# A change to a kernel

A Trainium2 kernel in raw Bass. Each change is traced through the code before it is run; then its result is given, and at the end why.

## The inputs

From the reference program:

~~~python
D_MODEL = 1024
BATCH = 1
SEQ = 256
DEPTH = 2
HEAD_DIM = 64
ROT_DIM = HEAD_DIM // 4
ROPE_THETA = 500000.0
NORM_EPS = 1e-6
MIX_WIDTH = D_MODEL
S5_WIDTH = MIX_WIDTH // 2
S5_GROUP = 16
S5_GROUPS = S5_WIDTH // S5_GROUP
S5_STATE = 64
MOBA_WIDTH = MIX_WIDTH - S5_WIDTH
MOBA_HEADS = MOBA_WIDTH // HEAD_DIM
MOBA_BLOCK = 256
MOBA_TOPK = 3
MOBA_QCHUNK = 32
EVEN_SPLITS = (S5_WIDTH, MOBA_WIDTH, MOBA_WIDTH, MOBA_WIDTH)
EVEN_PROJ = sum(EVEN_SPLITS)
RWKV_WIDTH = MIX_WIDTH // 2
RWKV_HEADS = RWKV_WIDTH // HEAD_DIM
RWKV_W_LORA = 64
RWKV_A_LORA = 64
RWKV_G_LORA = 128
RWKV_GN_EPS = 64e-5
RWKV_SPLITS = (RWKV_WIDTH, RWKV_WIDTH, RWKV_WIDTH, RWKV_W_LORA, RWKV_A_LORA, RWKV_G_LORA)
RWKV_PROJ = sum(RWKV_SPLITS)
DSA_WIDTH = MIX_WIDTH - RWKV_WIDTH
DSA_HEADS = DSA_WIDTH // HEAD_DIM
DSA_IDX_HEADS = 4
DSA_IDX_DIM = HEAD_DIM
DSA_TOPK = 256
DSA_QBLOCK = 128
DSA_SPLITS = (DSA_WIDTH, HEAD_DIM, HEAD_DIM, DSA_IDX_HEADS * DSA_IDX_DIM, DSA_IDX_DIM, DSA_IDX_HEADS)
~~~

The reference program's inputs, by name, type and shape:

~~~text
x: float32 [1, 256, 1024]
e_norm_mix: float32 [1, 1024]
e_w_in: float32 [1, 1024, 2048]
s5_a_re: float32 [1, 32, 64]
s5_a_im: float32 [1, 32, 64]
s5_log_dt: float32 [1, 32]
s5_b_re: float32 [1, 32, 64, 16]
s5_b_im: float32 [1, 32, 64, 16]
s5_c_re: float32 [1, 32, 16, 64]
s5_c_im: float32 [1, 32, 16, 64]
s5_d: float32 [1, 512]
s5_glu_w: float32 [1, 512, 512]
s5_glu_b: float32 [1, 512]
e_w_out: float32 [1, 1024, 1024]
e_norm_ffn: float32 [1, 1024]
ffn_w_gate: float32 [1, 1024, 2816]
ffn_w_up: float32 [1, 1024, 2816]
ffn_w_down: float32 [1, 2816, 1024]
o_norm_mix: float32 [1, 1024]
o_w_in: float32 [1, 1024, 2756]
rwkv_mu: float32 [1, 1792]
rwkv_w0: float32 [1, 512]
rwkv_w_up: float32 [1, 64, 512]
rwkv_a0: float32 [1, 512]
rwkv_a_up: float32 [1, 64, 512]
rwkv_g_up: float32 [1, 128, 512]
rwkv_k_k: float32 [1, 512]
rwkv_k_a: float32 [1, 512]
rwkv_r_k: float32 [1, 8, 64]
rwkv_ln_w: float32 [1, 512]
rwkv_ln_b: float32 [1, 512]
o_w_out: float32 [1, 1024, 1024]
o_norm_ffn: float32 [1, 1024]
moe_router: float32 [1, 1024, 8]
moe_w_gate: float32 [1, 8, 1024, 3584]
moe_w_up: float32 [1, 8, 1024, 3584]
moe_w_down: float32 [1, 8, 3584, 1024]
final_norm: float32 [1024]
~~~

## The kernel

This version passes the check below. Parts that the changes do not touch are left out, as marked.

~~~python
import math
from contextlib import ExitStack
import numpy as np
import concourse.bass as bass
from concourse import mybir
D, T, P = 1024, 256, 128
KD, NT = D // P, T // P
HD, HEADS = 64, 8
MW = HEADS * HD
KM = MW // P
G5, C5, N5 = 32, 16, 64
R5, LC = G5 // 2, 4
N4 = T // LC
FFN, FFE, NE = 2816, 3584, 8
FB = 512
# ... lines 16 to 24 left out
SLOTS = 7
# ... lines 26 to 115 left out
def trunk(nc, a, consts_dram, out):
    f32, i32 = mybir.dt.float32, mybir.dt.int32
    ALU, ACT, AX = mybir.AluOpType, mybir.ActivationFunctionType, mybir.AxisListType.X
    ADD, SUB, MUL = ALU.add, ALU.subtract, ALU.mult
    v, act_, pe_ = nc.vector, nc.scalar, nc.tensor
# ... lines 121 to 124 left out
    def sem(name):
        if name not in sems:
            sems[name] = ctx.enter_context(nc.semaphore(name))
        return sems[name]
    STEPS = {"s5_prep": ["s5_raw", "pcol_first", "s5_angle", "s5p_ready", "sq0_summed", "s5_turns", "s5_powers", "s5_b", "u_scaled", "s5_gt",
                         "frac_ready", "h_ready", "s5_states", "out_hi0", "out_hi1", "glu_raw"],
# ... lines 131 to 140 stand in the diff
    f32r = mybir.dt.float32r
    spans = [("ring", PAIR_SLOTS * KD * FB), ("ring2", (SLOTS - PAIR_SLOTS) * KD * FB), ("arena", ARENA), ("yT", KD * T)]
    with ExitStack() as views:
        ring_r, ring2_r, arena_r, yT_r = (views.enter_context(nc.sbuf_tensor(n + "_r", [P, w], f32r)) for n, w in spans)
    ring, ring2, arena, yT_flat = (sb(n, w) for n, w in spans)
# ... lines 146 to 149 left out
    xnT = sb("xnT", KD * T)[:, :].rearrange("p (k t) -> p k t", k=KD)
    yT = yT_flat[:, :].rearrange("p (k t) -> p k t", k=KD)
    pcol = sb("pcol", NVEC)
    bank = [ctx.enter_context(nc.psum_tensor(f"bank{i}", [P, 512], f32)) for i in range(8)]
    def C(name):
        o, n = coff[name]
        return con[:, o:o + n]
    def col(name, i):
        return pcol[:, VOFF[name] + i:VOFF[name] + i + 1]
    def carve(base, start, sizes):
        got, at = {}, start
        for name, n in sizes:
            got[name] = base[:, at:at + n]
            at += n
        return got, at
    def slot(s, w=KD * FB):
        buf, at = (ring, s) if s < PAIR_SLOTS else (ring2, s - PAIR_SLOTS)
        return buf[:, at * KD * FB:at * KD * FB + w]
# ... lines 168 to 215 left out
    NFFN = 7
    NODD, NOUT = ([n for n in range(NB0) if nblocks[n][0] == name][0] for name in ("o_w_in", "o_w_out"))
    NH0 = 2 * (NOUT - NFFN)
    slot_sem = [sem(f"slot{i}_loaded") for i in range(SLOTS)]
    slot_of = [n if n < NFFN else 3 + (n - NFFN) % 4 for n in range(NB0)]
    loads_of = [slot_of[:n + 1].count(slot_of[n]) for n in range(NB0)]
# ... lines 222 to 224 left out
    used_when += [(sem("lo_done" if n < NWHOLE else "pair_used"), 2 * (n - NFFN) + 2) for n in range(NFFN, NOUT)]
# ... lines 226 to 228 left out
    H_ODD = 2 * (NODD - NFFN)
# ... lines 230 to 232 left out
    def odd_ready(p):
# ... lines 234 to 236 left out
        return sem("pair_used"), H_ODD + 2 * q + 2
    def shift_place(i):
        return 0 if i == 6 else i + 1
    def pair(h, w=2048):
# ... lines 241 to 264 left out
    def flat(ap):
        return ap.rearrange("p a b -> p (a b)")
# ... lines 267 to 271 left out
    L1, end = carve(arena, 0, L1_LAYOUT)
# ... lines 273 to 275 left out
    sc, end = carve(ring, 0, [("Em", KM * T), ("KK", KM * T), ("A", KM * T), ("T", MW), ("Z", MW),
                              ("lw", KM * T), ("L", KM * T), ("tmp", KM * T), ("U", MW), ("S", MW // 2), ("Slam", MW // 2)])
    assert end <= 2 * KD * FB
    after_attention, end = carve(arena, 14 * T, [("TT", MW), ("Vt", MW), ("Kt", MW), ("Bt", MW), ("At", MW), ("GV", MW),
# ... lines 280 to 286 stand in the diff
    Vd = L1["Vd"].rearrange("p (t c) -> p t c", t=NT)
    wi = L1["wi"].rearrange("p (t c) -> p t c", t=NT)
    md = L1["md"].rearrange("p (t c) -> p t c", t=NT)
    relu = L1["relu"].rearrange("p (h c) -> p h c", h=4)
    st8 = L1["st8"].rearrange("p (a h) -> p a h", a=4)
    lw, Lc, Em, KK, Ag, tmp4, rk = (x.rearrange("p (k t) -> p k t", k=KM) for x in (
        sc["lw"], sc["L"], sc["Em"], sc["KK"], sc["A"], sc["tmp"], L1["rk"]))
# ... lines 294 to 307 stand in the diff
    bon = L1["bon"].rearrange("p (t h) -> p t h", t=NT)
    Sc, Slam = (sc[n].rearrange("p (f n) -> p f n", f=KM) for n in ("S", "Slam"))
    y_rest = ring2_r[:, 3 * KD * FB:3 * KD * FB + KM * T].rearrange("p (k t) -> p k t", k=KM)
    y_rounded = yT_r[:, 0:KM * T].rearrange("p (k t) -> p k t", k=KM)
    def odd_out_parts(b):
        o = (slot_of[NOUT + b] - PAIR_SLOTS) * KD * FB
        return pair(2)[b], ring2_r[:, o:o + 2048]
# ... lines 315 to 358 left out
    lg, e1, e2, t16, sel, gate, rank = (MO[n].rearrange("p (t e) -> p t e", t=NT) for n in (
# ... lines 360 to 367 left out
    for c_ in range(NWC):
# ... lines 369 to 375 left out
    def expert_place(it, j):
        s = EXPERT_SLOTS[j % SLOTS]
        return slot(s), slot_sem[s], 16 * (NEB // SLOTS) * it + 16 * (slot_of.count(s) + j // SLOTS + 1)
# ... lines 379 to 386 left out
    UNITS = KM * NT
# ... lines 388 to 393 left out
    def _(sp):
        s5_in = sem("s5_loaded")
        def s5_eigenvalues():
            for i, name in enumerate(["s5_a_re", "s5_a_im"]):
                sp.dma_start(small[i], a[name][0].rearrange("(r s) p -> r (s p)", s=2)).then_inc(sem("s5_a_loaded"), 16)
            sp.dma_start(small[2][:, 0:2], a["s5_log_dt"][0].rearrange("(r s) -> r s", s=2)).then_inc(
# ... lines 400 to 405 left out
        def s5_outputs():
            for m, name in enumerate(["s5_c_re", "s5_c_im"]):
                sp.dma_start(Craw[:, m], a[name][0].rearrange("(k g) c p -> (g c) k p", k=4)).then_inc(
# ... lines 409 to 412 left out
        sp.dma_start(con[:, 0:NHEAD], consts_dram[:, 0:NHEAD]).then_inc(sem("consts_loaded"), 16)
# ... lines 414 to 416 left out
        sp.dma_start(pre["vecs"][0:rows, :], a[gain][0].rearrange("(n p) -> n p", p=P)).then_inc(sem("s5_a_loaded"), 16)
        x_columns(1).then_inc(sem("x_in_Y_out"), 16)
        for n, (name, c, w) in enumerate(nblocks):
            if n == 0:
                sp.dma_start(view(0)[:, 0:4, :], src_of(name, c, w)[:, 0:4, :]).then_inc(sem("w0_first"), 16)
                sp.dma_start(view(0)[:, 4:KD, :], src_of(name, c, w)[:, 4:KD, :]).then_inc(slot_sem[0], 16)
                sp.dma_start(con[:, NHEAD:NFIRST], consts_dram[:, NHEAD:NFIRST]).then_inc(sem("more_consts_loaded"), 16)
                s5_inputs()
                continue
            if n == 2:
                s5_outputs()
                sp.dma_start(con[:, NFIRST:], consts_dram[:, NFIRST:]).then_inc(sem("all_consts_loaded"), 16)
            if n in (5, 6):
                sp.wait_ge(*step("s5_states"))
                sp.wait_ge(*step("K_done"))
            if loads_of[n] > 1:
                sp.wait_ge(*used_when[max(m for m in range(n) if slot_of[m] == slot_of[n])])
            sp.dma_start(view(n), src_of(name, c, w)).then_inc(slot_sem[slot_of[n]], 16)
        def load_block(e, j):
# ... lines 436 to 445 left out
            sp.dma_start(w.rearrange("p (k n) -> p k n", k=src.shape[1]), src).then_inc(loaded, 16)
        def load_expert(it, e):
            for j in range(NEB):
                sp.wait_ge(sem("block_used"), NEB * it + j - SLOTS + 1)
# ... lines 450 to 456 stand in the diff
        for j in (3, 4, 5, 6):
            sp.wait_ge(*used_when[NOUT + min(j - 3, 1)])
            load_block(0, j)
        for j in range(SLOTS, NEB):
            sp.wait_ge(sem("block_used"), j - SLOTS + 1)
# ... lines 462 to 464 left out
        sp.wait_ge(*step("work_ready"))
# ... lines 466 to 469 left out
        for t in range(NT):
            for i in range(2):
                half_d = slice(D // 2 * i, D // 2 * i + D // 2)
                sp.wait_ge(sem("y_final"), 2 * t + i + 1)
                sp.dma_start(out[0, t * P:t * P + P, half_d], htok[:, t, half_d]).then_inc(sem("out_stored"), 16)
        sp.wait_ge(sem("out_stored"), 16 * NT * 2)
    @block.gpsimd
    def _(pool):
        pl = nc.gpsimd
        chain = [0]
        def link(ins):
            chain[0] += 1
            ins.then_inc(sem("pool_chain"), 1)
            pool.wait_ge(sem("pool_chain"), chain[0])
        pl.memset(pre["Bz"], 0.0).then_inc(step("s5_zero")[0], 1)
        pool.wait_ge(*step("tilde_done"))
# ... lines 486 to 493 left out
        for t in range(NT):
            pool.wait_ge(sem("mk_raw"), t + 1)
            pool.wait_ge(sem("T_ready"), 2 * t + 2)
            mk = tile_of[t]["MK"].rearrange("p (h x) -> p h x", h=HEADS)
            pl.tensor_tensor(mk, mk, pair_mask[:, None, :].to_broadcast([P, HEADS, P]), MUL).then_inc(
                sem("mk_ready"), 1)
        pool.wait_ge(*step("sparse0_copied"))
        pl.tensor_tensor(hT[:, :, 0:P], hT[:, :, 0:P], sparse_out.rearrange("p (k n) -> p k n", k=KD), ADD).then_inc(
            step("sparse_added")[0], 1)
        pool.wait_ge(*step("bon_copied"))
        for t in range(NT):
            own = tile_of[t]
            pool.wait_ge(sem("gate_copied"), t + 1)
            pl.tensor_tensor(own["P1"], L1["lnw"], own["gs"], MUL).then_inc(step(f"p1_ready{t}")[0], 1)
            P2 = own["P2"].rearrange("p (h n) -> p h n", h=HEADS)
            link(pl.tensor_tensor(P2, own["Vt"].rearrange("p (h n) -> p h n", h=HEADS),
                                  bon[:, t, :, None].to_broadcast([P, HEADS, HD]), MUL))
            link(pl.tensor_tensor(own["P2"], own["P2"], L1["lnb"], ADD))
            pl.tensor_tensor(own["P2"], own["P2"], own["gs"], MUL).then_inc(step(f"p2_ready{t}")[0], 1)
# ... lines 513 to 537 left out
    def _(act):
# ... lines 539 to 548 left out
        def link(ins):
            chain[0] += 1
            ins.then_inc(sem("act_chain"), 1)
# ... lines 552 to 568 left out
        for i in range(4):
            act_.activation(flat(xnT[:, 2 * i:2 * i + 2, :]), flat(hT[:, 2 * i:2 * i + 2, :]), ACT.Square).then_inc(
# ... lines 571 to 674 left out
                act.wait_ge(sem("pair_used"), h - 2)
# ... lines 676 to 697 left out
        def split_xn(m, i):
            act.wait_ge(sem("xn_done"), 2 * m + i + 1)
            act.wait_ge(sem("pair_used"), FIRST_HALF[m] + i + 1)
            act_.activation(flat(XHI[m][:, 4 * i:4 * i + 4, :]), flat(xnT[:, 4 * i:4 * i + 4, :]), ACT.Copy).then_inc(
# ... lines 702 to 712 left out
        for h in range(3, 2 * len(ffn_steps) + 3):
            kind, c = ffn_steps[(h - 4) // 2] if h >= 4 and h % 2 == 0 else ("", 0)
            if kind == "gate":
                w = min(FB, FFN - c * FB) // P
                act.wait_ge(sem("pair_used"), h - 2)
# ... lines 718 to 726 left out
            if kind == "up":
                w = min(FB, FFN - c * FB) // P
                act.wait_ge(sem("hprod_done"), c + 1)
                if c >= 2:
                    act.wait_ge(sem("pair_used"), 2 * ffn_steps.index(("down", c - 2)) + 2)
# ... lines 732 to 759 left out
        def odd_attention(u):
            attention(u, UNITS, p0, L1["pT"], lambda w: yT[:, KM + w % KM, w // KM * P:w // KM * P + P])
# ... lines 762 to 764 left out
        act_.activation(shf[0:64, 12, :], shf[0:64, 12, :], ACT.Tanh).then_inc(sem("lora_in"), 1)
        act_.activation(shf[:, 13, :], shf[:, 13, :], ACT.Sigmoid).then_inc(sem("lora_in"), 1)
# ... lines 767 to 779 left out
        for dst, name in ((L1["lnw"], "rwkv_ln_w"), (L1["lnb"], "rwkv_ln_b")):
            act.dma_start(dst, a[name][0:1, :].to_broadcast([P, MW])).then_inc(sem("lora_loaded"), 16)
# ... lines 782 to 786 left out
        act.wait_ge(*step("kk_raw"))
        act_.activation(flat(tmp4), flat(KK), ACT.Square).then_inc(step("kk_sq")[0], 1)
        act.wait_ge(*step("kk_ss"))
        act_.activation(L1["st8"][:, 0:16], bank[3][:, 0:16], ACT.Sqrt).then_inc(step("kk_norm")[0], 1)
        act.wait_ge(*step("L_done"))
        act_.activation(flat(Em), flat(Lc), ACT.Exp, scale=-DECAY)
        act_.activation(flat(Lc), flat(Lc), ACT.Exp, scale=DECAY)
        act_.activation(flat(lw), flat(lw), ACT.Exp, scale=DECAY).then_inc(step("exps_done")[0], 1)
# ... lines 795 to 797 left out
        def kk_wide():
            act.wait_ge(*step("kk_inv"))
            act_.activation(sc["tmp"].rearrange("p (i d) -> p i d", d=HD),
                            L1["st8"][:, 0:16][:, :, None].to_broadcast([P, 16, HD]), ACT.Copy).then_inc(
                step("kk_wide")[0], 1)
        def sparse_copy():
            act.wait_ge(*step("sparse0_done"))
            act.wait_ge(sem("shifted"), 7)
# ... lines 806 to 828 stand in the diff
                last = act_.activation(MK[t][:, :, j, :, :], bank[4 + j][:, :].rearrange("p (f m n) -> p f m n", f=KM, m=2),
                                       ACT.Copy)
            last.then_inc(sem("mk_raw"), 1)
        def token_copy(t, i):
            act.wait_ge(sem("tok_T"), 4 * t + i + 1)
            act_.activation(tile_of[t][("Vt", "Kt", "Bt", "At")[i]], bank[6 + i % 2][:, :], ACT.Copy).then_inc(
                sem("tok_copied"), 1)
        def state_reader_copy(t):
            act.wait_ge(*step(f"WT{t}"))
            for ci in range(2):
                act_.activation(WT[t][:, ci], bank[ci][:, 0:T].rearrange("p (f n) -> p f n", f=KM), ACT.Copy).then_inc(
                    sem("WT_copied"), 1)
        def update_copy(c):
            t, R = c // 2, slice(CHUNK * (c % 2), CHUNK * (c % 2) + CHUNK)
            act.wait_ge(*((sem("U_done"), c) if c else (sem("U0_done"), 1)))
            act_.activation(sc["U"][R, 0:T], Ubank[t][0][R, :], ACT.Copy).then_inc(sem("U_copied"), 1)
        def group_std(t):
            act.wait_ge(sem("ya_done"), t + 1)
            act_.activation(sc["yb"], sc["ya"], ACT.Square).then_inc(sem("ya_squared"), 1)
            act.wait_ge(sem("gn_var"), t + 1)
# ... lines 849 to 854 stand in the diff
        token_copy(1, 0)
# ... lines 856 to 873 stand in the diff
        update_copy(3)
        group_std(0)
        yc_copy(0)
# ... lines 877 to 911 left out
        def y_main(n):
# ... lines 913 to 921 left out
            act_.activation(MO["Y"][0:CAP, FB:FB + FM], bank[5][0:CAP, 0:FM], ACT.Copy).then_inc(sem("Y_copied"), 1)
# ... lines 923 to 959 left out
        for t in range(NT):
            first, second, rest = (MO["m12"][:, o + t:o + t + 1] for o in (4, 8, 6))
# ... lines 962 to 967 left out
            act_.activation(MO["m12"][:, 10 + t:11 + t], second, ACT.Sqrt, scale=1.0 / D, bias=rest).then_inc(
                sem("final_rms"), 1)
    @block.vector
    def _(dve):
        chain = [0]
        def link(ins):
            chain[0] += 1
            ins.then_inc(sem("dve_chain"), 1)
# ... lines 976 to 989 left out
        def add_squares(n, i, sq=xnT):
            dve.wait_ge(sem("sq_done"), 4 * n + i + 1)
            ins = v.tensor_tensor(flat(sq[:, 0:2, :]), flat(sq[:, 0:2, :]), flat(sq[:, 2 * i:2 * i + 2, :]), ADD)
            if i == 3:
                ins.then_inc(step(f"sq{n}_summed")[0], 1)
# ... lines 995 to 1252 left out
                dve.wait_ge(sem("pair_used"), h - 2)
# ... lines 1254 to 1270 left out
                dve.wait_ge(sem("pair_used"), 2)
# ... lines 1272 to 1274 left out
        def first_odd_lo(x):
# ... lines 1276 to 1278 left out
            c_ = slice(x * 1024, x * 1024 + 1024)
# ... lines 1280 to 1309 left out
            link(v.tensor_tensor(L1["diff"].rearrange("p (k t) -> p k t", k=2), x[:, :, 0:T], x[:, :, 1:T + 1], SUB))
            for k in range(2):
                last = v.scalar_tensor_tensor(shf[:, 2 * i + k, :], L1["diff"][:, k * T:k * T + T],
                                              col("rwkv_mu", 2 * i + k), x[:, k, 1:T + 1], MUL, ADD)
            last.then_inc(sem("shifted"), 1)
        def odd_copy(p):
            dve.wait_ge(*odd_ready(p))
            b, i = bank[ODD_BANKS[p]], ODD_PAIRS[p]
            if i < 7:
                ins = by_rstd(raw[:, shift_place(i) % 2, :, 1:T + 1], b)
            elif i < 10:
                ins = by_rstd(draw[:, 2 * i - 14:2 * i - 12, :], b)
            else:
                v.tensor_tensor(draw[:, 6, :], b[:, 0:T], rstd[:, :], MUL)
                ins = v.tensor_tensor(draw[0:HD + 4, 7, :], b[0:HD + 4, T:2 * T], rstd[0:HD + 4, :], MUL)
# ... lines 1325 to 1347 left out
        def index_scores(t):
# ... lines 1349 to 1353 left out
            for h in range(1, 4):
                ins = v.scalar_tensor_tensor(acc, relu[:, h, 0:nk], wi[:, t, h:h + 1], acc, MUL, ADD)
                if h < 3:
                    link(ins)
                else:
                    ins.then_inc(sem("acc_done"), 1)
# ... lines 1360 to 1382 left out
        def rwkv_decay():
# ... lines 1384 to 1386 left out
            v.tensor_tensor(flat(lw), flat(Lc), flat(lw), SUB).then_inc(step("L_done")[0], 1)
        def rwkv_kk():
# ... lines 1389 to 1391 left out
            last.then_inc(step("kk_raw")[0], 1)
        def rwkv_kk_inverse():
            dve.wait_ge(*step("kk_norm"))
            kn = L1["st8"][:, 0:16]
            link(v.tensor_scalar(kn, kn, 1e-12, None, ALU.max))
            v.reciprocal(kn, kn).then_inc(step("kk_inv")[0], 1)
# ... lines 1398 to 1403 left out
        def rwkv_bonus():
# ... lines 1405 to 1408 left out
            dve.sem_inc(step("rk_done")[0], 1)
        def rwkv_scaled():
            dve.wait_ge(*step("exps_done"))
# ... lines 1412 to 1414 left out
        def rwkv_kk_unit(i):
            dve.wait_ge(*step("kk_back"))
# ... lines 1417 to 1421 left out
        def rwkv_tilde(i):
            f = slice(2 * i, 2 * i + 2)
            v.tensor_tensor(flat(Ag[:, f]), flat(Ag[:, f]), flat(Em[:, f]), MUL)
            v.scalar_tensor_tensor(AR[:, f, 0, :], KK[:, f, :], -1.0, lw[:, f, :], MUL, MUL).then_inc(
# ... lines 1426 to 1452 left out
        for u in range(UNITS + 1):
            if u < UNITS:
                scores(u, UNITS, p0, lambda u: md[:, u // KM, :])
            if u == 0:
                dve.wait_ge(sem("sc_read"), UNITS + 1)
            if u:
                normalise(u - 1, UNITS, p0)
            behind_scores(u)
        dve.wait_ge(*step("tilde_done"))
        pair_mask = con[:, coff["before"][0]:coff["before"][0] + P]
        def y_rests(t):
            if not t:
# ... lines 1465 to 1471 stand in the diff
            hi, lo = odd_out_parts(b)
            return v.tensor_tensor(lo[:, o], slot(s)[:, o], hi[:, o].bitcast(f32), SUB)
        def triangles(t, hh):
            own = tile_of[t]
            T4, TT4 = (own[n].rearrange("p (f j n) -> p f j n", f=KM, j=2) for n in ("T", "TT"))
            MB4 = own["MB"].rearrange("p (f j x) -> p f j x", f=KM, j=2)
# ... lines 1478 to 1487 left out
            last.then_inc(sem("A_copied"), 1)
            dve.wait_ge(sem("A_copied"), 2 * t + hh + 1)
# ... lines 1490 to 1492 left out
        def level_z(t, n):
            dve.wait_ge(sem(f"Z_done{t}"), n + 1)
            v.tensor_tensor(Zm[t], bank[2 * t][:, :].rearrange("p (h n) -> p h n", h=HEADS),
                            C(f"level{LEVELS[n + 1]}")[:, None, :].to_broadcast([P, HEADS, CHUNK]), MUL).then_inc(
                sem(f"Z_copied{t}"), 1)
        def level_t(t, n):
            own = tile_of[t]
            dve.wait_ge(sem(f"TZ_done{t}"), n + 1)
            if n < 4:
                v.tensor_tensor(own["T"], own["T"], bank[2 * t][:, :], ADD)
            v.tensor_tensor(own["TT"], own["TT"], bank[2 * t + 1][:, :], ADD).then_inc(sem(f"TT_ready{t}"), 1)
        def update_copy(c):
            t, R = c // 2, slice(CHUNK * (c % 2), CHUNK * (c % 2) + CHUNK)
            dve.wait_ge(*((sem("U_done"), c) if c else (sem("U0_done"), 1)))
            v.tensor_copy(sc["U"][R, T:2 * T], Ubank[t][1][R, :]).then_inc(sem("U1_copied"), 1)
        def next_state(c):
# ... lines 1509 to 1512 left out
            else:
                v.tensor_copy(Sc, ds).then_inc(sem("S_ready"), 1)
            if c < NCH - 2:
# ... lines 1516 to 1522 stand in the diff
                last = v.tensor_reduce(st_j[:, 0, j, :], Ybank[t][j].rearrange("p (f n) -> p f n", f=KM), AX, ADD)
            link(last)
            link(v.tensor_scalar(st8[:, 0, :], st8[:, 0, :], -1.0 / HD, None, MUL))
        def group_centre(t):
            for j in range(2):
                last = v.tensor_tensor(ya4[:, :, j, :], Ybank[t][j].rearrange("p (f n) -> p f n", f=KM),
                                       st_j[:, 0, j, :][:, :, None].to_broadcast([P, KM, HD]), ADD)
            last.then_inc(sem("ya_done"), 1)
# ... lines 1531 to 1550 stand in the diff
        level_t(0, 0)
        for n in range(1, 5):
            level_z(0, n)
            level_z(1, n - 1)
            level_t(0, n)
            level_t(1, n - 1)
# ... lines 1557 to 1584 stand in the diff
            if i == 3:
                ins.then_inc(step("hsq_summed")[0], 1)
            else:
                link(ins)
# ... lines 1589 to 1813 left out
    def _(pe):
# ... lines 1815 to 1817 left out
        ident = C("ident")
# ... lines 1819 to 1836 left out
        def keep_warm(b, n):
            for _ in range(n):
                pe_.matmul(b[:, 0:2 * P], ident, con[:, 0:2 * P], start=True, stop=True)
# ... lines 1840 to 2067 left out
        def gate_products():
            loaded(4)
            pe.wait_ge(sem("gelu_done"), 1)
            for m in range(KM):
                for k in range(KM):
                    last = pe_.matmul(half(bank[m // 2], m), view(4)[:, k, m * P:m * P + P], yT[:, k, :],
                                      start=(k == 0), stop=(k == KM - 1))
                if m % 2:
                    last.then_inc(sem("z_done"), 1)
# ... lines 2077 to 2104 left out
        def split_half(n, x, b, x_ready, first_bank_done=None, between=None):
# ... lines 2106 to 2111 left out
            for i in range(-(-cols // P)):
                c_ = slice(i * P, min(i * P + P, cols))
# ... lines 2114 to 2121 left out
            last.then_inc(sem("pair_used"), 1)
        def first_odd_half():
            xhi, xlo = XHI[2], XLOS[2]
            hi, lo = half_parts(NODD, 0)
            for kp in range(2):
# ... lines 2127 to 2131 left out
                for i in range(4):
                    c_ = slice(i * P, i * P + P)
# ... lines 2134 to 2138 left out
            last.then_inc(sem("pair_used"), 1)
        def ffn_down_last(c, n):
# ... lines 2141 to 2144 left out
            for i in range(KD):
                c_ = slice(i * P, i * P + P)
# ... lines 2147 to 2154 left out
            last.then_inc(sem("pair_used"), 2)
        def ffn_down(c, n):
# ... lines 2157 to 2160 left out
            for x in range(2):
                pe.wait_ge(sem("lo_done"), 2 * (n - NFFN) + x + 1)
                hi, lo = half_parts(n, x)
                for i in range(KD):
                    for j in range(w // 2):
                        c_, jj = slice(i * P, i * P + P), x * (w // 2) + j
# ... lines 2167 to 2169 left out
                last.then_inc(sem("pair_used"), 1)
# ... lines 2171 to 2188 left out
        pe.wait_ge(sem("pair_used"), 2 * len(ffn_steps))
        pe.sem_inc(sem("into_h"), 1)
        def whole_half(n, x, b, first_bank_done):
# ... lines 2192 to 2200 left out
            last.then_inc(sem("pair_used"), 1)
# ... lines 2202 to 2222 left out
        for t in range(NT):
            pe_.transpose(bank[2][:, T * t:T * t + P], draw[:, 4, t * P:t * P + P], ident)
            pe_.transpose(bank[2][:, T * t + P:T * t + P + HD + 4], draw[0:HD + 4, 7, t * P:t * P + P],
                          ident[0:HD + 4, 0:HD + 4]).then_inc(sem("kv_T"), 1)
# ... lines 2227 to 2251 left out
        def project_sparse(w):
# ... lines 2253 to 2258 left out
            pe.wait_ge(sem("o_copied"), UNITS + w + 1)
# ... lines 2260 to 2264 left out
            if w == KM - 1:
                last.then_inc(step("sparse0_done")[0], 1)
        def project_sparse_late(tiles):
            for i in tiles:
                for k in range(KM, KD):
                    pe_.matmul(half(bank[2 + i // 2], i)[:, P:2 * P], view(NOUT + i // 4)[:, k, (i % 4) * P:(i % 4) * P + P],
                               yT[:, k, P:2 * P], start=(k == KM and i % 2 == 0), stop=False, skip_group_check=True)
        ROWS = [slice(CHUNK * i, CHUNK * i + CHUNK) for i in range(2)]
        ACROSS = ROWS[::-1]
        def kk_squares():
            pe.wait_ge(sem("odd_copied"), 9)
            pe.wait_ge(*step("kk_sq"))
# ... lines 2277 to 2280 left out
            last.then_inc(step("kk_ss")[0], 1)
        def kk_turn_back():
            pe.wait_ge(*step("kk_wide"))
# ... lines 2284 to 2288 left out
            last.then_inc(step("kk_back")[0], 1)
# ... lines 2290 to 2307 left out
        def key_products(t):
            for f in range(KM):
                for j, ci, R, rows, cs_ in each_tile(t):
                    last = pe_.matmul(bank[4 + j][R, P * f:P * f + P], shf[rows, 4 + f, cs_], AR[rows, f, :, cs_],
                                      start=True, stop=True)
# ... lines 2313 to 2327 stand in the diff
        pe.wait_ge(sem("odd_rope"), 5)
        index_products(0)
        low_rank(0)
# ... lines 2331 to 2336 left out
        for u in range(UNITS + 2):
            attention(u, UNITS, lambda f, j: draw[HD * j:HD * j + HD, f, :],
                      lambda f, j: L1["kd"][HD * j:HD * j + HD, :],
                      lambda kt, h: Vd[:, kt, :], L1["pT"], dsa_first, between=lambda: in_between(u))
            if u == 0:
                pe.wait_ge(sem("odd_copied"), 7)
# ... lines 2343 to 2356 stand in the diff
        def jcol(f, j):
            return slice(T * j + f * HD, T * j + f * HD + HD)
        def turn_to_tokens(t, i):
            tc = slice(t * P, t * P + P)
            if i == 1:
                pe.wait_ge(sem("kb_scaled"), 4 * t + 4)
            if i >= 2:
# ... lines 2364 to 2370 stand in the diff
                if i < 3:
                    last = pe_.transpose(bank[6 + i % 2][:, k * P:k * P + P], src[:, k, tc], ident)
                else:
                    for ci in range(2):
                        cs_ = slice(t * P + CHUNK * ci, t * P + CHUNK * ci + CHUNK)
                        last = pe_.matmul(bank[7][ACROSS[ci], k * P:k * P + P], src[:, k, cs_], ident,
                                          start=True, stop=True)
            last.then_inc(sem("tok_T"), 1)
# ... lines 2379 to 2388 left out
        def level_t(t, n):
            pe.wait_ge(sem(f"Z_copied{t}"), n + 1)
            for h in range(HEADS):
                xc = slice(CHUNK * h, CHUNK * h + CHUNK)
                if n < 4:
                    for R, A in zip(ROWS, ACROSS):
                        pe_.matmul(bank[2 * t][R, xc], TT[t][A, h, :], Zm[t][A, h, :], start=True, stop=True)
# ... lines 2396 to 2409 stand in the diff
            pe.wait_ge(sem("tok_copied"), 7 + t)
            for f in range(KM):
                for j in range(2):
                    for R, A in zip(ROWS, ACROSS):
# ... lines 2414 to 2423 stand in the diff
                pe.wait_ge(sem("S_ready"), 2)
            for f in range(KM):
                for ci, A in enumerate(ACROSS):
                    for j in range(2):
                        last = pe_.matmul(bank[ci][ROWS[j], HD * f:HD * f + HD], tile_of[t]["At"][A, hcol(f, j)],
# ... lines 2429 to 2436 stand in the diff
                pe.wait_ge(sem("U1_copied"), 2)
            for f in range(KM):
                for j in range(2):
                    for R, A in zip(ROWS, ACROSS):
                        pe_.matmul(Ubank[t][j][R, HD * f:HD * f + HD], TT[t][A, 2 * f + j, :],
                                   tile_of[t]["GV"][A, jcol(f, j)],
# ... lines 2443 to 2445 left out
                                          tile_of[t]["Vt"][R, hcol(f, j)],
# ... lines 2447 to 2464 left out
                        pe_.matmul(bank[0][rows, HD * f:HD * f + HD], tile_of[t]["Kt"][R, hcol(f, j)],
                                   tile_of[t]["Vt"][R, hcol(f, j)], start=(f == 0), stop=False, skip_group_check=True)
# ... lines 2467 to 2480 left out
                        last = pe_.matmul(bank[0][rows, HD * f:HD * f + HD], tile_of[t]["Bt"][R, hcol(f, j)],
                                          sc["U"][R, jcol(f, j)], start=False, stop=(f == KM - 1),
                                          skip_group_check=True)
                last.then_inc(sem("dS_done"), 1)
        def chunk_outputs_of(c):
# ... lines 2486 to 2488 left out
            for f in range(KM):
                for j in range(2):
                    last = pe_.matmul(Ybank[t][j][R, HD * f:HD * f + HD], MB[t][R, f, j, 1, :], sc["U"][R, jcol(f, j)],
# ... lines 2492 to 2500 stand in the diff
        turn_to_tokens(0, 3)
        pe.wait_ge(sem("tok_copied"), 4)
        removal_products(1, 1)
        pe.wait_ge(sem("A_copied"), 3)
        key_products(1)
        level_t(0, 0)
        turn_to_tokens(1, 0)
        turn_to_tokens(1, 1)
        level_z(0, 1)
        level_z(1, 0)
        turn_to_tokens(1, 2)
        level_t(0, 1)
# ... lines 2513 to 2519 stand in the diff
        level_t(1, 1)
        level_z(0, 3)
# ... lines 2522 to 2531 stand in the diff
        state_readers(0)
        first_updates(0)
        chunk_keys(0)
# ... lines 2535 to 2551 left out
        chunk_reads(3)
        chunk_state(3)
        chunk_outputs_of(3)
        EARLY = 5
# ... lines 2556 to 2564 stand in the diff
            for t in range(NT):
                last = pe_.transpose(bank[2 * t + k // 4][:, (k % 4) * P:(k % 4) * P + P], xnT[:, k, t * P:t * P + P], ident)
                if k % 4 == 3:
                    last.then_inc(sem("xtok_T"), 1)
# ... lines 2569 to 2713 left out
~~~

## The check

Each version is built for the chip and then run in the instruction-level simulator with its race detector on. The run must end, and the outputs must be finite and agree with the reference within bounds. A version can fail by a data race, a semaphore race, a deadlock, NaN or inf, wrong values, a read of memory that it has not written, or a refusal by the build. The simulator fills memory that was never written with NaN and refuses most reads of bytes that still belong to an earlier tile.

## Change 1, to the kernel above

~~~diff
--- before.py
+++ after.py
@@ -131,10 +131,10 @@
              "s5_turned": ["s5_raw_T", "c_T", "K_done"],
              "s5_pool": ["s5_zero", "sparse_added", "p1_ready0", "p2_ready0", "p1_ready1", "p2_ready1"],
              "s5_act": ["xw_first", "xw_all", "s5_sin", "pcol_ready", "c_copied", "d0_ready", "b_spread", "table_ready", "kernel_ready", "glu_hi"],
-             "rwkv_prep": ["sq1_summed", "first_lo", "sq2_summed", "kk_raw", "L_done", "kk_inv", "rk_done", "tilde_half", "tilde_done", "y_rest0", "out_rest0", "y_rest1", "out_rest1"],
-             "rwkv_act": ["kk_sq", "kk_norm", "exps_done", "kk_wide", "sparse0_copied", "bon_copied", "out_rounded0", "out_rounded1"],
+             "rwkv_prep": ["sq1_summed", "first_lo", "sq2_summed", "kk_raw", "L_done", "kk_inv", "rk_done", "tilde_half", "tilde_done", "out_rest0", "out_rest1", "y_rest0", "y_rest1"],
+             "rwkv_act": ["kk_sq", "kk_norm", "exps_done", "kk_wide", "out_rounded0", "out_rounded1", "bon_copied", "sparse0_copied"],
              "routing": ["hsq_summed", "sel_ready", "m12_done", "count_read", "work_ready"],
-             "rwkv_turned": ["kk_ss", "kk_back", "sparse0_done", "bonus_done", "GV0", "GV1", "gate0", "gate1", "WT0", "WT1"]}
+             "rwkv_turned": ["kk_ss", "gate0", "gate1", "kk_back", "sparse0_done", "bonus_done", "GV0", "GV1", "WT0", "WT1"]}
     def step(name):
         of = [k for k in STEPS if name in STEPS[k]][0]
         return sem(of), STEPS[of].index(name) + 1
@@ -280,7 +280,7 @@
                                                  ("WT", MW), ("ya", MW), ("yb", MW), ("yq", MW)])
     assert end <= sum(w for _, w in L1_LAYOUT[:[n for n, _ in L1_LAYOUT].index("raw")])
     sc.update(after_attention)
-    sc.update({"gs": L1["diff"], "P2": L1["WA"], "AR": flat(xnT)})
+    sc.update({"AR": flat(xnT)})
     shf = L1["shift"].rearrange("p (k t) -> p k t", k=14)
     draw = L1["draw"].rearrange("p (k t) -> p k t", k=8)
     raw = L1["raw"].rearrange("p (b k t) -> p b k t", b=2, k=2)
@@ -294,14 +294,17 @@
     AR = sc["AR"].rearrange("p (k m t) -> p k m t", k=KM, m=2)
     lam = L1["lam"].rearrange("p (k c) -> p k c", k=KM)
     Kh, Bh = Em, KK
-    tile_of = [{n: sc[n] for n in ("T", "Z", "TT", "Vt", "Kt", "Bt", "At", "GV", "WT", "gs")}]
+    tile_of = [{n: sc[n] for n in ("T", "Z", "TT", "Vt", "Kt", "Bt", "At", "GV", "WT")}]
     tile_of[0].update({"MB": sc["lw"], "MK": sc["L"], "P1": sc["tmp"][:, 0:MW], "P2": L1["WA"]})
     second, end = carve(ring2, 3 * KD * FB + KM * T, [("MB", 2 * MW), ("MK", 2 * MW), ("T", MW), ("Z", MW)])
     assert end <= (SLOTS - PAIR_SLOTS) * KD * FB
     second["WT"] = second["T"]
     second.update({"TT": L1["TT1"], "Vt": sc["tmp"][:, MW:2 * MW], "At": sc["ya"], "GV": sc["yb"]})
-    second.update(carve(arena, 0, [("Kt", MW), ("Bt", MW), ("gs", MW), ("unused", MW), ("P1", MW), ("P2", MW)])[0])
+    second.update(carve(arena, 0, [("Kt", MW), ("Bt", MW), ("yq", MW), ("unused", MW), ("P1", MW), ("P2", MW)])[0])
     tile_of.append(second)
+    tile_of[0]["yq"] = sc["yq"]
+    for t_, own in enumerate(tile_of):
+        own["gs"] = ring2[:, 3 * KD * FB + MW * t_:3 * KD * FB + MW * t_ + MW]
     MB, MK = ([x[n].rearrange("p (f j m n) -> p f j m n", f=KM, j=2, m=2) for x in tile_of] for n in ("MB", "MK"))
     TT, Tm, Zm = ([x[n].rearrange("p (h n) -> p h n", h=HEADS) for x in tile_of] for n in ("TT", "T", "Z"))
     WT = [x["WT"].rearrange("p (i f n) -> p i f n", i=2, f=KM) for x in tile_of]
@@ -450,7 +453,7 @@
                 load_block(e, j)
         sp.wait_ge(*used_when[NOUT - 2])
         load_block(0, 0)
-        sp.wait_ge(sem("TZ_done0"), 5)
+        sp.wait_ge(sem("y_done"), NT)
         load_block(0, 1)
         sp.wait_ge(sem("bonus_used"), NT)
         load_block(0, 2)
@@ -806,23 +809,35 @@
             for b in range(2):
                 last = act_.activation(sparse_out[:, 512 * b:512 * b + 512], bank[b][:, :], ACT.Copy)
             last.then_inc(step("sparse0_copied")[0], 1)
-        for u in range(2, UNITS + 2):
+        def round_out(b, i):
+            if not i:
+                act.wait_ge(sem("pair_used"), H_ODD + 8)
+                act.wait_ge(slot_sem[slot_of[NOUT + b]], 16 * loads_of[NOUT + b])
+            o = slice(1024 * i, 1024 * i + 1024)
+            ins = act_.activation(odd_out_parts(b)[0][:, o], slot(slot_of[NOUT + b])[:, o], ACT.Copy)
+            if i:
+                ins.then_inc(step(f"out_rounded{b}")[0], 1)
+        def gate_copy(t):
+            act.wait_ge(*step(f"gate{t}"))
+            act_.activation(tile_of[t]["gs"], bank[2 + t][:, :], ACT.Copy).then_inc(sem("gate_copied"), 1)
+        def bonus_copy():
+            act.wait_ge(*step("bonus_done"))
+            act_.activation(L1["bon"], bank[4][:, 0:NT * HEADS], ACT.Copy).then_inc(step("bon_copied")[0], 1)
+        for u in range(2, UNITS + 1):
             odd_attention(u)
             if u == 2:
+                gate_copy(0)
+                gate_copy(1)
                 kk_wide()
+            if 3 <= u < UNITS - 1:
+                round_out((u - 3) // 2, (u - 3) % 2)
             if u == UNITS - 1:
+                bonus_copy()
                 sparse_copy()
         def yc_copy(t):
             act.wait_ge(sem("yc_T"), t + 1)
-            act_.activation(y_rounded[:, :, t * P:t * P + P], bank[1][:, :].rearrange("p (k n) -> p k n", k=KM),
+            act_.activation(y_rounded[:, :, t * P:t * P + P], bank[t][:, :].rearrange("p (k n) -> p k n", k=KM),
                             ACT.Copy).then_inc(sem("yc_copied"), 1)
-        def round_out(b):
-            act.wait_ge(sem("pair_used"), H_ODD + 8)
-            act.wait_ge(slot_sem[slot_of[NOUT + b]], 16 * loads_of[NOUT + b])
-            for i in range(2):
-                o = slice(1024 * i, 1024 * i + 1024)
-                last = act_.activation(odd_out_parts(b)[0][:, o], slot(slot_of[NOUT + b])[:, o], ACT.Copy)
-            last.then_inc(step(f"out_rounded{b}")[0], 1)
         def key_copy(t):
             act.wait_ge(sem("A_done"), 3 * t + 3)
             for j in range(2):
@@ -849,6 +864,7 @@
             act_.activation(st8[:, 2, :], st8[:, 1, :], ACT.Sqrt, scale=1.0 / HD, bias=C("gn_eps")).then_inc(
                 sem("gn_std"), 1)
         key_copy(0)
+        odd_attention(UNITS + 1)
         for i in range(4):
             token_copy(0, i)
         key_copy(1)
@@ -856,18 +872,11 @@
         token_copy(1, 1)
         token_copy(1, 2)
         token_copy(1, 3)
-        act.wait_ge(*step("bonus_done"))
-        act_.activation(L1["bon"], bank[4][:, 0:NT * HEADS], ACT.Copy).then_inc(step("bon_copied")[0], 1)
         for t in range(NT):
             act.wait_ge(*step(f"GV{t}"))
             act_.activation(tile_of[t]["GV"], bank[6 + t][:, :], ACT.Copy).then_inc(sem("GV_copied"), 1)
-        round_out(0)
-        for t in range(NT):
-            act.wait_ge(*step(f"gate{t}"))
-            act_.activation(tile_of[t]["gs"], bank[6 + t][:, :], ACT.Copy).then_inc(sem("gate_copied"), 1)
         state_reader_copy(0)
         update_copy(0)
-        round_out(1)
         update_copy(1)
         state_reader_copy(1)
         update_copy(2)
@@ -1465,7 +1474,7 @@
                 dve.wait_ge(*used_when[NOUT - 1])
             dve.wait_ge(sem("yc_copied"), t + 1)
             c_ = slice(t * P, t * P + P)
-            v.tensor_tensor(y_rest[:, :, c_], bank[1][:, :].rearrange("p (k n) -> p k n", k=KM),
+            v.tensor_tensor(y_rest[:, :, c_], bank[t][:, :].rearrange("p (k n) -> p k n", k=KM),
                             y_rounded[:, :, c_].bitcast(f32), SUB).then_inc(step(f"y_rest{t}")[0], 1)
         def out_rests(b, i):
             o, s = slice(1024 * i, 1024 * i + 1024), slot_of[NOUT + b]
@@ -1516,7 +1525,7 @@
                 dve.wait_ge(sem("S_ready"), c + 1)
                 link(v.tensor_tensor(Slam, Sc, lam[:, :, c + 1:c + 2].to_broadcast([P, KM, HD]), MUL))
         st_j = L1["st8"].rearrange("p (a f j) -> p a j f", a=4, j=2)
-        ya4, yq3 = sc["ya"].rearrange("p (f j n) -> p f j n", f=KM, j=2), sc["yq"].rearrange("p (h n) -> p h n", h=HEADS)
+        ya4 = sc["ya"].rearrange("p (f j n) -> p f j n", f=KM, j=2)
         def group_sums(t):
             dve.wait_ge(sem("y_done"), t + 1)
             for j in range(2):
@@ -1531,20 +1540,23 @@
             dve.wait_ge(sem("ya_done"), t + 1)
         def group_weighted(t):
             dve.wait_ge(*step(f"p1_ready{t}"))
-            if t:
-                dve.wait_ge(sem("yc_T"), t)
-            v.tensor_tensor(sc["yq"], sc["ya"], tile_of[t]["P1"], MUL)
+            v.tensor_tensor(tile_of[t]["yq"], sc["ya"], tile_of[t]["P1"], MUL)
             dve.wait_ge(sem("ya_squared"), t + 1)
             v.tensor_reduce(st8[:, 1, :], sc["yb"].rearrange("p (h n) -> p h n", h=HEADS), AX, ADD).then_inc(
                 sem("gn_var"), 1)
         def group_scaled(t):
+            yq = tile_of[t]["yq"]
+            yq3 = yq.rearrange("p (h n) -> p h n", h=HEADS)
             dve.wait_ge(sem("gn_std"), t + 1)
             link(v.reciprocal(st8[:, 3, :], st8[:, 2, :]))
             link(v.tensor_tensor(yq3, yq3, st8[:, 3, :][:, :, None].to_broadcast([P, HEADS, HD]), MUL))
             dve.wait_ge(*step(f"p2_ready{t}"))
-            v.tensor_tensor(sc["yq"], sc["yq"], tile_of[t]["P2"], ADD).then_inc(sem("bonus_used"), 1)
+            v.tensor_tensor(yq, yq, tile_of[t]["P2"], ADD).then_inc(sem("bonus_used"), 1)
         triangles(0, 0)
         triangles(0, 1)
+        dve.wait_ge(*step("out_rounded0"))
+        out_rests(0, 0)
+        out_rests(0, 1).then_inc(step("out_rest0")[0], 1)
         level_z(0, 0)
         triangles(1, 0)
         triangles(1, 1)
@@ -1557,28 +1569,25 @@
         update_copy(0)
         level_z(1, 4)
         next_state(0)
+        dve.wait_ge(*step("out_rounded1"))
+        out_rests(1, 0)
         level_t(1, 4)
         update_copy(1)
         next_state(1)
-        dve.wait_ge(*step("out_rounded0"))
-        out_rests(0, 0)
+        out_rests(1, 1).then_inc(step("out_rest1")[0], 1)
         update_copy(2)
         group_sums(0)
         next_state(2)
-        out_rests(0, 1).then_inc(step("out_rest0")[0], 1)
+        group_centre(0)
         update_copy(3)
-        group_centre(0)
         group_weighted(0)
-        group_scaled(0)
         group_sums(1)
         group_centre(1)
+        group_scaled(0)
         group_weighted(1)
+        group_scaled(1)
         y_rests(0)
-        group_scaled(1)
-        dve.wait_ge(*step("out_rounded1"))
-        out_rests(1, 0)
         y_rests(1)
-        out_rests(1, 1).then_inc(step("out_rest1")[0], 1)
         def add_hsq(i):
             dve.wait_ge(sem("sq_done"), 12 + i + 1)
             ins = v.tensor_tensor(flat(hsq[:, 0:2, :]), flat(hsq[:, 0:2, :]), flat(hsq[:, 2 * i:2 * i + 2, :]), ADD)
@@ -2313,15 +2322,30 @@
             last.then_inc(sem("A_done"), 1)
         def first_removal_products():
             pe.wait_ge(*step("sparse0_copied"))
+            pe.wait_ge(sem("gate_copied"), NT)
             pe.wait_ge(*step("tilde_half"))
             removal_products(0, 0)
             pe.wait_ge(*step("tilde_done"))
             removal_products(0, 1)
+        def gate_products():
+            pe.wait_ge(*step("kk_norm"))
+            for t in range(NT):
+                pe_.matmul(bank[2 + t][:, :], shf[:, 13, t * P:t * P + P], L1["GU"], start=True, stop=True).then_inc(
+                    step(f"gate{t}")[0], 1)
+        def bonus_products():
+            pe.wait_ge(*step("rk_done"))
+            for t in range(NT):
+                for k in range(KM):
+                    o = HEADS * t + 2 * k
+                    last = pe_.matmul(bank[4][:, o:o + 2], rk[:, k, t * P:t * P + P], C("pair"), start=True, stop=True)
+            last.then_inc(step("bonus_done")[0], 1)
         def in_between(u):
             if u == 1:
                 odd_half(5, 1)
             if u == 2:
-                keep_warm(bank[2], 3)
+                gate_products()
+            if u == UNITS - 1:
+                bonus_products()
             if u == UNITS:
                 first_removal_products()
             project_sparse(u - 3)
@@ -2343,14 +2367,16 @@
                 odd_half(5, 0)
                 kk_squares()
             if u == 3:
+                pe.wait_ge(sem("gate_copied"), 1)
                 kk_turn_back()
             if u == UNITS:
                 pe.wait_ge(sem("sc_read"), 2 * UNITS)
+                pe.wait_ge(*step("bon_copied"))
                 key_products(0)
         def yc_transpose(t):
             pe.wait_ge(sem("bonus_used"), t + 1)
             for k in range(KM):
-                last = pe_.transpose(bank[1][:, k * P:k * P + P], sc["yq"][:, k * P:k * P + P], ident)
+                last = pe_.transpose(bank[t][:, k * P:k * P + P], tile_of[t]["yq"][:, k * P:k * P + P], ident)
             last.then_inc(sem("yc_T"), 1)
         def hcol(f, j):
             return slice((2 * f + j) * HD, (2 * f + j) * HD + HD)
@@ -2364,7 +2390,7 @@
                 pe.wait_ge(sem("tok_copied"), 4 * t + i - 1)
             elif t:
                 pe.wait_ge(sem("A_copied"), 4)
-            else:
+            elif i:
                 pe.wait_ge(sem("o_copied"), 2 * UNITS)
             src = (shf[:, 8:12, :], Kh, Bh, AR[:, :, 0, :])[i]
             for k in range(KM):
@@ -2396,14 +2422,6 @@
                 for R in ROWS:
                     last = pe_.matmul(bank[2 * t + 1][R, xc], Zm[t][R, h, :], TT[t][R, h, :], start=True, stop=True)
             last.then_inc(sem(f"TZ_done{t}"), 1)
-        def bonus_products():
-            pe.wait_ge(sem("mk_raw"), 2)
-            pe.wait_ge(*step("rk_done"))
-            for t in range(NT):
-                for k in range(KM):
-                    o = HEADS * t + 2 * k
-                    last = pe_.matmul(bank[4][:, o:o + 2], rk[:, k, t * P:t * P + P], C("pair"), start=True, stop=True)
-            last.then_inc(step("bonus_done")[0], 1)
         def key_values(t):
             pe.wait_ge(sem("mk_ready"), t + 1)
             pe.wait_ge(sem("tok_copied"), 4 * t + 4)
@@ -2414,10 +2432,6 @@
                         last = pe_.matmul(bank[6 + t][A, jcol(f, j)], MK[t][R, f, j, 0, :], tile_of[t]["Vt"][R, hcol(f, j)],
                                           start=True, stop=True)
             last.then_inc(step(f"GV{t}")[0], 1)
-        def gate_product(t):
-            pe.wait_ge(sem("GV_copied"), t + 1)
-            pe_.matmul(bank[6 + t][:, :], shf[:, 13, t * P:t * P + P], L1["GU"], start=True, stop=True).then_inc(
-                step(f"gate{t}")[0], 1)
         def state_readers(t):
             pe.wait_ge(sem(f"TT_ready{t}"), 5)
             if t:
@@ -2429,8 +2443,8 @@
                                           TT[t][A, 2 * f + j, :], start=True, stop=True)
             last.then_inc(step(f"WT{t}")[0], 1)
         def first_updates(t):
-            pe.wait_ge(*step("bon_copied"))
-            pe.wait_ge(sem("gate_copied"), NT)
+            pe.wait_ge(sem("mk_raw"), 2)
+            pe.wait_ge(sem("GV_copied"), NT)
             pe.wait_ge(sem(f"TT_ready{t}"), 5)
             if t:
                 pe.wait_ge(sem("U_copied"), 2)
@@ -2492,9 +2506,9 @@
                                       start=False, stop=(f == KM - 1), skip_group_check=True)
             if c % 2:
                 last.then_inc(sem("y_done"), 1)
+        turn_to_tokens(0, 0)
         pe.wait_ge(sem("mk_raw"), 1)
         removal_products(1, 0)
-        turn_to_tokens(0, 0)
         turn_to_tokens(0, 1)
         level_z(0, 0)
         turn_to_tokens(0, 2)
@@ -2513,7 +2527,6 @@
         turn_to_tokens(1, 3)
         level_t(1, 0)
         level_z(0, 2)
-        bonus_products()
         level_z(1, 1)
         level_t(0, 2)
         key_values(0)
@@ -2522,10 +2535,8 @@
         key_values(1)
         level_z(1, 2)
         level_t(0, 3)
-        gate_product(0)
         level_t(1, 2)
         level_z(0, 4)
-        gate_product(1)
         level_z(1, 3)
         level_t(0, 4)
         level_t(1, 3)
@@ -2556,9 +2567,10 @@
         pe.wait_ge(sem("ya_done"), 1)
         project_sparse_late(range(EARLY))
         yc_transpose(0)
-        project_sparse_late(range(EARLY, KD))
-        pe.wait_ge(*step("y_rest0"))
+        project_sparse_late(range(EARLY, KD - 1))
         yc_transpose(NT - 1)
+        project_sparse_late([KD - 1])
+        keep_warm(bank[6], 1)
         pe.wait_ge(sem("yc_copied"), NT)
         pe.wait_ge(sem("o_copied"), 2 * UNITS)
         def turn_scaled(k):
~~~

### Trace

1. Hunks in order.
 - STEPS: reorders `rwkv_prep`, `rwkv_act` and `rwkv_turned`, which changes the wait values.
 - Views: `gs` leaves `L1["diff"]` and arena 1024:1536 for `ring2` at `3 * KD * FB + MW * t_`. `yq` becomes per tile, and tile 1's takes arena 1024:1536.
 - SP: `load_block(0, 1)` waits `y_done` 2 instead of `TZ_done0` 5.
 - ACT: gate copies move to u=2, `round_out` to u=3..6, the bonus copy to u=7; `odd_attention(9)` follows `key_copy(0)`; the old late copies go; `yc_copy` reads `bank[t]`.
 - DVE: `y_rests` reads `bank[t]`; `out_rests` move earlier; the group order changes; the `yc_T` wait goes.
 - PE: gate products go to banks 2 and 3 at u=2, bonus products to bank 4 at u=7; waits are added and moved; `yc_transpose` writes `bank[t]`; `first_updates` waits `mk_raw` 2 and `GV_copied` 2.
 - Pool: no hunk.

2. Step counts. UNITS = 4 * 2 = 8. ACT: u=2 gives `kk_wide` (4); u=3,4 give `out_rounded0` (5) at u=4; u=5,6 give `out_rounded1` (6); u=7 gives `bon_copied` (7), then `sparse0_copied` (8). This matches the list. DVE gives out_rest0, out_rest1, y_rest0, y_rest1, which also matches. PE: `kk_squares` at u=0, gates in `in_between(2)`, `kk_turn_back` at u=3, `sparse0_done` from w=3 at u=6, bonus at u=7, then GV and WT. All three lists agree with issue order.

3. Does `gs` overwrite live weights? Its columns are 12288:12800 and 12800:13312 of `ring2`, the first 1024 columns of its fourth slot, which `y_rest` also uses. `odd_half(5, 0)` runs at u=0 and `odd_half(5, 1)` in `in_between(1)`. The gate matmuls follow on PE, and the Trainium skill says matmuls complete in program order, so `act.wait_ge(*step(f"gate{t}"))` comes after both. At the far end, `y_rests(0)` follows `group_scaled(1)`, whose `dve.wait_ge(*step(f"p2_ready{t}"))` means that Pool has read both `gs`. `second` begins 1024 columns in, so it does not overlap. Closed.

4. Are banks 2 and 3 safe for the gates? The bank 3 square sums are read by the ACT Sqrt that increments `kk_norm`, and `gate_products` waits for it. `kk_turn_back` waits `gate_copied` 1 and then `kk_wide`; ACT issues `gate_copy(1)` before `kk_wide`, and its queue is strict FIFO. `first_removal_products` waits `gate_copied` 2. The banks that `kk_turn_back` writes are left out, but both gate reads lie ahead of `kk_wide`.

5. Bonus in bank 4: `bonus_products` waits only `rk_done`, while `key_products` needs `sc_read` 16 before writing banks 4 and 5. Could a score still be read there? The score banks and `behind_scores` are left out, so this stays undecided. After the bonus, `pe.wait_ge(*step("bon_copied"))` protects the copy from `key_products(0)`.

6. Deadlock around `key_copy(0)` before `odd_attention(9)`. `key_copy(0)` needs `A_done` 3: two removal products in `in_between(8)` and `key_products(0)` after attention(8). Those wait for `sparse0_copied`, `bon_copied` and `gate_copied`, all finished on ACT by u=7, and for DVE's tilde steps. None needs ACT's unit 9. No printed cycle.

7. Pool has no hunk, but the meaning of its waits has moved. The lines are `pool.wait_ge(*step("bon_copied"))`, then for each t `pool.wait_ge(sem("gate_copied"), t + 1)`, a write of `own["P1"]`, and `link(pl.tensor_tensor(P2, own["Vt"]...` .
 Before the change, ACT did the bonus copy after `token_copy(1, 3)`, and the gate copies after both GV copies, so these waits covered every token copy. Now both are met during attention: `gate_copied` is 2 after u=2 and `bon_copied` is met at u=7.
 What else orders Pool? The mask loop's last trip waits `mk_raw` 2 and `T_ready` 4. `sparse0_copied` is met at u=7.

8. Trip t=0. Pool reads tile 0's `Vt`, written by ACT's `token_copy(0, 0)`. ACT order is `key_copy(0)`, unit 9, `token_copy(0, 0..3)`, `key_copy(1)`, and the last increments `mk_raw` to 2. ACT is FIFO, so `mk_raw` 2 covers this read. Tile 0 closes.

9. Trip t=1. Tile 1's `Vt` is `sc["tmp"][:, MW:2 * MW]`. Its writer is `token_copy(1, 0)`, which ACT issues after `key_copy(1)`; it waits `tok_T` 5, which follows PE's `turn_to_tokens(1, 0)`. Does any Pool wait reach it?
 - `mk_raw` 2 is incremented one instruction group too early.
 - `T_ready` has no printed increment; its threshold 2t+2 fits the two `triangles` calls per tile. `triangles(1, 1)` follows `removal_products(1, 1)`, which PE issues after `tok_copied` 4, not 5.
 - `gate_copied` 2 and `bon_copied` are long met.
 - `link` orders Pool only with itself.
 The Pool lines from the mask loop to `p2_ready` are printed without a gap. So Pool's read of `Vt[1]` and ACT's write of it have nothing between them.

10. A second conflict in the same trip: tile 1's `P1` and `P2` are arena 2048:2560 and 2560:3072. If `shift` begins the arena, as the reuse suggests, those are `shf[:, 8:12]`, which `turn_to_tokens(1, 0)` transposes. PE issues that after `key_products(1)` and `level_t(0, 0)`, whereas Pool is released by the `mk_raw` of `key_copy(1)`, which follows `key_products(1)` alone. The L1 layout lines are left out, so this supports the finding but is not needed for it.

11. Could timing hide step 9? Pool first does its mask multiply, a sparse add and four tile 0 operations, so the copy may well land first. Nothing makes it do so, however. The old cover came from the ACT order that was removed; the race detector asks for an ordering edge, not a lucky interval.

12. Remaining places.
 - `out_rests` write columns 0:2048 of the output slots, while the sparse projection reads k = 4..7, columns 2048 on, so they are disjoint. Each half waits `out_rounded`.
 - `round_out` comes after the gate waits, hence after the last `odd_half`.
 - `yc_transpose(t)` writes banks 0 and 1; the `bonus_used` that it waits for comes after DVE's last group work on tile t, and per-tile `yq` makes the dropped `yc_T` wait unnecessary.
 - `load_block(0, 1)` waiting on `y_done` 2 is later than `TZ_done0` 5, and no printed line before `y_done` needs that block.
 - `turn_to_tokens(0, 0)` drops the `o_copied` wait for bank 6; attention's banks are left out, so this is undecided.

13. Weighing: the certain fault is the missing edge between ACT's `token_copy(1, 0)` and Pool's P2 multiply for tile 1, with the probable overwrite of v by `P1[1]` beside it. Both are unordered accesses to SBUF and hold on every schedule. The bank 4 and bank 6 questions are only possible faults. The forecast is a data race on tile 1's `Vt` or on the bytes under its `P1`.

Verdict before the run: it fails with a data race (chance of passing: 14 in 100).

### Result

The version failed with a data race.

~~~text
RaceCondition: Single-core race (core 0)
WRITE(arena) without proper synchronization with prior op READ(arena) which is PE instruction #3017, but this WRITE is only synchronized with PE instructions through #2984.
Prior Instruction I-7138 :  PE Matmult wait:S[A_copied]>=4 out=[dt.float32@bank6_set:[[512, 128], [1, 128]]] in=[dt.float32@con_set:[[3718, 128], [1, 128]], dt.float32@arena_set+2176:[[14120, 128], [1, 128]]] start_tensor_calc=True stop_tensor_calc=True is_transpose=True tile_size=(128, 128) tile_position=(0, 0) 
Current Instruction I-525 :  PL TensorTensor wait:S[gate_copied]>=2 out=[dt.float32@arena_set+2048:[[14120, 128], [1, 512]]] in=[dt.float32@arena_set+11412:[[14120, 128], [1, 512]], dt.float32@ring2_set+12800:[[16384, 128], [1, 512]]] op=AluOpType.mult  update:S[s5_pool]++1
~~~

## Trying a fix

Step 10 found this pair: arena column 2176 is `shf[:, 8, 128:256]`, read by `turn_to_tokens(1, 0)`, PE #3017; I-525 writes `P1[1]` at 2048:2560 with PE covered only to #2984. Waiting for `tok_copied` 5 orders both this write and step 9's `Vt[1]` read.

~~~diff
--- before.py
+++ after.py
@@ -508,4 +508,5 @@
             own = tile_of[t]
             pool.wait_ge(sem("gate_copied"), t + 1)
+            pool.wait_ge(sem("tok_copied"), 4 * t + 1)
             pl.tensor_tensor(own["P1"], L1["lnw"], own["gs"], MUL).then_inc(step(f"p1_ready{t}")[0], 1)
             P2 = own["P2"].rearrange("p (h n) -> p h n", h=HEADS)
~~~

ACT increments `tok_copied` to 5 only after waiting for the transposes of `turn_to_tokens(1, 0)` and copying `Vt[1]`, so both conflicts close. Later increments follow on the same ACT queue. That PE and ACT work needs no `p1_ready` or `p2_ready`, so no printed cycle arises. A second fault, in the moved group work, late bank uses or `y_done` load, could still have been hidden; the printed orders there look sound. Chance of passing: 78 in 100.

The patched version passed the check.

The run confirms the wait: the check passes, though the patched version was not run on a chip. It cures the fault. It gives up the overlap of Pool's tile 1 products with `turn_to_tokens(1, 0)` and its copy. At t=0 it adds no order, since `mk_raw` 2 already follows `token_copy(0, 0)` on ACT. Moving tile 1's `P1` and `P2` to free columns would be another place, but the `Vt` read would still need the wait.

## Why change 1 failed

The rule is that a semaphore wait orders only what its producer had done or waited for by that increment. In the original kernel the gate and bonus copies stood after `token_copy(1, 3)` on ACT, so Pool's waits on them covered all the token copies and, through `tok_T`, their transposes.

A chip could be harmed (not run): the Trainium skill's architecture page says engines run in parallel and synchronise only through semaphores, so `P1` could overwrite v before PE transposes it.

The trace in hindsight. Steps 7 and 9 decided it and hold. Step 10 describes the pair that the message names, but treats it as "not needed for it". `P1` is Pool's first tile 1 write after the mask loop, ahead of the `Vt` read that step 13 ranks first.

The message's offset bears out step 10's guess that `shift` begins the arena. Step 9's reading of `T_ready` rested on left-out lines.

The run of the patched version also meets no error from the bank 4 and bank 6 doubts of steps 5 and 12, as far as the check sees.

To carry over. When a producer's copies move earlier on their queue, list what each consumer's wait on them used to imply about other buffers, including readers of bytes the consumer overwrites, and recheck each such read and overwrite.
